# A change to a kernel

A Trainium2 kernel in Tile. Each change is traced through the code before it is run; then its result is given, and at the end why.

## The inputs

From the reference program:

~~~python
D_MODEL = 1024
BATCH = 1
SEQ = 512
DEPTH = 1
RET_HEADS = 4
RET_DK = 128
RET_DV = 256
RET_CHUNK = 128
DIFF_HEADS = 4
DIFF_DK = 128
DIFF_DV = 256
Q_BLOCK = 128
ROPE_THETA = 10000.0
N_GROUPS = 4
EXPERTS_PER_GROUP = 8
N_EXPERTS = 32
TOP_K = 2
D_EXPERT = 512
MOE_BLOCK = 128
EPS = 1e-6
RET_QK = 512
RET_V = 1024
DIFF_QK = 1024
DIFF_V = 1024
IN_OFFSETS = (512, 1024, 2048, 3072, 4096, 5120, 6144, 7168)
D_IN = 8192
kernel_name = "hybrid_retention_diffattn_hmoe_block"
_drawn_inputs = setup_inputs
def setup_inputs(seed: int = 0) -> dict:
    key = jax.random.key(seed)
    ks = jax.random.split(key, 24)
    f32 = jnp.float32
    D = D_MODEL
    def nrm(k, shape, scale):
        return jax.random.normal(k, shape, f32) * scale
    return {
        "x": nrm(ks[0], (BATCH, SEQ, D), 1.0),
        "c": nrm(ks[1], (BATCH, D), 1.0),
        "positions": jnp.broadcast_to(jnp.arange(SEQ, dtype=jnp.int32)[None, :], (BATCH, SEQ)),
        "w_ada": nrm(ks[2], (DEPTH, D, 6 * D), D ** -0.5),
        "b_ada": nrm(ks[3], (DEPTH, 6 * D), 0.02),
        "norm_mix": 1.0 + nrm(ks[4], (DEPTH, D), 0.02),
        "w_in": nrm(ks[5], (DEPTH, D, D_IN), D ** -0.5),
        "w_ret_o": nrm(ks[6], (DEPTH, RET_V, D), RET_V ** -0.5),
        "w_diff_o": nrm(ks[7], (DEPTH, DIFF_V, D), DIFF_V ** -0.5),
        "lam_q1": nrm(ks[8], (DEPTH, DIFF_DK), 0.1),
        "lam_k1": nrm(ks[9], (DEPTH, DIFF_DK), 0.1),
        "lam_q2": nrm(ks[10], (DEPTH, DIFF_DK), 0.1),
        "lam_k2": nrm(ks[11], (DEPTH, DIFF_DK), 0.1),
        "diff_norm": 1.0 + nrm(ks[12], (DEPTH, DIFF_DV), 0.02),
        "w_out": nrm(ks[13], (DEPTH, D, D), D ** -0.5),
        "norm_ffn": 1.0 + nrm(ks[14], (DEPTH, D), 0.02),
        "w_router_group": nrm(ks[15], (DEPTH, D, N_GROUPS), D ** -0.5),
        "b_router_group": nrm(ks[16], (DEPTH, N_GROUPS), 0.01),
        "w_router_expert": nrm(ks[17], (DEPTH, D, N_GROUPS * EXPERTS_PER_GROUP), D ** -0.5),
        "b_router_expert": nrm(ks[18], (DEPTH, N_GROUPS * EXPERTS_PER_GROUP), 0.01),
        "w_exp_gate": nrm(ks[19], (DEPTH, N_EXPERTS, D, D_EXPERT), D ** -0.5),
        "w_exp_up": nrm(ks[20], (DEPTH, N_EXPERTS, D, D_EXPERT), D ** -0.5),
        "w_exp_down": nrm(ks[21], (DEPTH, N_EXPERTS, D_EXPERT, D), D_EXPERT ** -0.5),
        "norm_final": 1.0 + nrm(ks[22], (D,), 0.02),
    }
def setup_inputs(seed=0):
    import zlib
    import numpy as np
    out = dict(_drawn_inputs(seed))
    spreads = {}
    factors = {'lam_q1': 3.713,
     'lam_k1': 4.359,
     'lam_q2': 3.756,
     'lam_k2': 3.045,
     'diff_norm': 13.147,
     'b_router_group': 131.974,
     'b_router_expert': 17.396,
     'norm_final': 22.296,
     'norm_ffn': 5.468}
    for name, (base, spread) in spreads.items():
        noise = np.random.default_rng([zlib.crc32(name.encode()), seed]).standard_normal(out[name].shape)
        drawn = base * np.exp(spread * noise) if base else spread * noise
        out[name] = __import__('jax').numpy.asarray(drawn.astype(out[name].dtype))
    for name, factor in factors.items():
        out[name] = (out[name] * factor).astype(out[name].dtype)
    return out
~~~

## The kernel

This version passes the check below. Parts that the changes do not touch are left out, as marked.

~~~python
from contextlib import ExitStack
import numpy as np
import concourse.bass as bass
from concourse import mybir
F32 = mybir.dt.float32
F32R = mybir.dt.float32r
BF16 = mybir.dt.bfloat16
I32 = mybir.dt.int32
U32 = mybir.dt.uint32
AF = mybir.ActivationFunctionType
ALU = mybir.AluOpType
AX = mybir.AxisListType
PSUM = bass.MemoryType.PSUM
DRAM = bass.MemoryType.DRAM
P = 128
D = 1024
S = 512
KD = D // P
NT = S // P
EPS = 1e-6
NEXP = 32
CAP = 64
NBLK = 18
NEG = -1e30
NMW4 = 2
NFIX = 4
BLOCKS = [[[0], [1]], [[2], [3]], [[4], None], [[5], None]]
BLOCKS += [[[p], [p + 1]] for p in range(6, 16, 2)]
BLOCKS += [[[p, p + 1], [p + 2, p + 3]] for p in range(16, NEXP, 4)]
NBIG, NMID = 2, 10
NB = len(BLOCKS)
ROWS = {"w_exp_gate": 4, "w_exp_up": 4, "w_exp_down": 2}
FACTOR = slice(6, 8)
EARLY = 3
SIDE_AT = 2, 4, 4, 5
SIDES = [[(j // 2, j % 2, i) for j in range(4) if SIDE_AT[j] == k for i in range(NT)] for k in range(KD)]
UNITS = [0, 1, 4, 9, 2, 5, 10, 3, 6, 11, 7, 8, 12]
ADA_STEP, ADA_WAIT = 3, 22
RET_WAITS = (4, (2, 5), 2), (3, (4, 6), 2)
DIFF_WAITS = (5, (2, 4, 4), 3), (5, (2, 4, 4), 0)
START_STEPS = (1, 2, 2, 2, 1)
ROTARY = (0, 0, 1, 1, 1)
ROWS_AT, COL_AT = 6, 12
TOP_PAD, RET_PAD, GATHER_PAD, MOE_PAD = 120, 96, 64, 8
LAMBDA_INIT = 0.8 - 0.6
TWO_PI = 2.0 * np.pi
C_IDENT = 0
C_INV, C_SIGN, C_ESLOT = 128, 129, 130
C_EGRP = C_ESLOT + NB
C_IOTAE = C_EGRP + 32
C_PIDX = C_IOTAE + 32
C_CBASE = C_PIDX + 1
C_CBASE2 = C_CBASE + 128
C_IOTA = C_CBASE2 + 128
C_MASK = C_IOTA + 512
C_END = C_MASK + 128
# ... lines 57 to 66 left out
        at = [h or halves[0] for h in halves]
# ... lines 68 to 81 left out
def pi_parts():
    parts, rest = [], TWO_PI
    for bits in (7, 7, 8):
        m, ex = np.frexp(rest)
        v = np.ldexp(np.floor(m * 2 ** bits), ex - bits)
        parts.append(float(v))
        rest = rest - v
    parts.append(float(np.float32(rest)))
    return parts
def block(x, k):
    return x.rearrange("s (q c j) -> s q j c", j=4, c=P)[:, k // 4, k % 4, :]
def hidden(x, k):
    return x.rearrange("s (q c j) -> s q j c", j=2, c=P)[:, k // 2, k % 2, :]
class Rows:
    def __init__(self, tiles):
        self.tiles = tiles
    def __getitem__(self, at):
        p, k, c = at
        return self.tiles[k // 4][p, k % 4, c]
def open_pool(tc, name, bufs=1, **kw):
    st = ExitStack()
    return st.enter_context(tc.tile_pool(name=name, bufs=bufs, **kw)), st.close
def block_kernel(tc, a, out):
    nc = tc.nc
    vec, act, pe, pool = nc.vector, nc.scalar, nc.tensor, nc.gpsimd
    def left(name, bufs=1):
        return open_pool(tc, name, bufs, side="left", reuse_waits="tile")
    def right(name, bufs=1):
        return open_pool(tc, name, bufs, side="right", reuse_waits="tile")
# ... lines 111 to 113 left out
    top.tile([P, TOP_PAD], F32, name="pad")
# ... lines 115 to 122 left out
    modrow = dram.tile([4, D], F32, name="modrow")
    cst = cp.tile([P, C_IOTA], F32, name="cst")
    ident = cst[:, C_IDENT:C_IDENT + P]
    ones = cp.tile([P, 1], F32, name="ones")
    vec.memset(ones, 1.0)
    mhalf = cp.tile([P, NT], F32, name="mhalf")
    vec.memset(mhalf, -0.5)
    magic = cp.tile([P, 3], F32, name="magic")
    for j, v in enumerate((12582912.0, -12582912.0, float(np.pi / 2))):
        vec.memset(magic[:, j:j + 1], v)
    def small(name, cols, dt=F32, p=cp, bufs=None):
        return p.tile([P, cols], dt, name=name, bufs=bufs)
    def split_kp(src, off):
        hi = wp.tile([P, 2, 512], F32R, name="whi", bufs=3)
        lo = wp.tile([P, 2, 512], F32R, name="wlo", bufs=3)
        act.copy(hi, src[:, off:off + 2, :])
        vec.tensor_sub(lo, src[:, off:off + 2, :], hi.bitcast(F32))
        return hi, lo
    def load_half(pieces, r0, rows):
        st = wp.tile([P, 4, 512], F32, name="wst", bufs=2)
        off = 0
        for src, c0, w in pieces:
            nc.sync.dma_start(st[:, 0:rows // P, off:off + w],
                              src[r0:r0 + rows, c0:c0 + w].rearrange("(k p) n -> p k n", p=P))
            off += w
        return st
    def load_group(pieces, kps=()):
        kps = list(kps)
        for kh in range(len(kps) // 2, 2):
            st = load_half(pieces, 512 * kh, 512)
            kps += [split_kp(st, 0), split_kp(st, 2)]
        return kps
    lanes = []
    def tick():
        for lane in list(lanes):
            if next(lane, 0) == 0:
                lanes.remove(lane)
    def drain(lane):
        while lane in lanes:
            tick()
# ... lines 163 to 177 left out
    def new_banks():
        return [pj.tile([P, S], F32, name="pj") for _ in range(4)]
    def group(pieces, dhi, dlo, transposed, needs=None, kps=()):
        kps = load_group(pieces, kps)
        banks = new_banks()
        for kp in range(4):
            if kp == 3:
                drain(needs)
            for b in range(4):
                products(banks[b], b, kp, kps[kp], dhi, dlo, transposed)
        return banks
    x4 = a["x"][0].rearrange("(i p) d -> p i d", p=P)
    rows = ap_.tile([32, P], F32, name="rows")
# ... lines 191 to 195 left out
    for i in range(NT):
        if i % 2 == 0:
            xp2 = ap_.tile([P, 2048], F32, name="wa", bufs=5)
# ... lines 199 to 201 left out
    posi = ap_.tile([P, S], I32, name="posi")
    lamv = ap_.tile([P, 4, P], F32, name="lamv")
    lamp = ap_.tile([P, 2, P], F32, name="lamp")
# ... lines 205 to 212 left out
    hhi, hlo = [Rows([hp.tile([P, 4, S], F32R, name=f"ew{j}") for j in js]) for js in (range(2), range(2, 4))]
    cosT = rot.tile([P, S], F32, name="cosT")
    sinT = rot.tile([P, S], F32, name="sinT")
    mod0 = small("mod0", 2 * KD)
    A1 = small("A1", KD)
    xhT = ap_.tile([P, KD, S], F32, name="xhT")
    w2hi = hla.tile([P, KD, S], F32R, name="xhi")
    w2lo = hla.tile([P, KD, S], F32R, name="xlo")
    ang = ap_.tile([P, S], F32, name="ang")
    kf = ap_.tile([P, S], F32, name="kf")
# ... lines 223 to 236 left out
    def lambda_columns():
        vec.tensor_mul(lamp[:, 0, :], lamv[:, 0, :], lamv[:, 1, :])
        vec.tensor_mul(lamp[:, 1, :], lamv[:, 2, :], lamv[:, 3, :])
        vec.reduce_sum(lams, lamp, axis=AX.X)
        act.activation(lame, lams, AF.Exp)
        vec.tensor_scalar(dnb, dnb, 1.0 - LAMBDA_INIT, None, op0=ALU.mult)
        vec.tensor_sub(nlam, lame[:, 1:2], lame[:, 0:1])
        vec.tensor_scalar(nlam, nlam, -LAMBDA_INIT, None, op0=ALU.add)
    first = (0, 512), (256, 768)
    NJ = len(START_STEPS)
    k0s = [sum(START_STEPS[:j]) for j in range(NJ)]
    was, wst = {}, {}
    sTb = ap_.tile([P, KD, 32], F32, name="sTb")
    sel = ap_.tile([P, 1], F32, name="sel")
    def load_step(j):
# ... lines 252 to 255 left out
        for kh in range(n):
            r = 1024 // n
            wa = ap_.tile([P, 2048], F32, name="wa", bufs=5).rearrange("p (k s n) -> p k s n", s=2, n=n * P)
# ... lines 259 to 264 left out
        st = wp.tile([P, 2, 2, 512], F32, name="wst", bufs=2)
# ... lines 266 to 271 left out
    def run(it):
        for _ in it:
            pass
    def merged(*its):
        its = list(its)
        while its:
            its = [it for it in its if next(it, 0) is None]
            yield
    def step_weights(j, gs=(0, 1)):
        n, k0 = START_STEPS[j], k0s[j]
        for g in gs:
            if g:
                h_, l_ = w2hi[:, k0:k0 + n, :], w2lo[:, k0:k0 + n, :]
            else:
                h_, l_ = [wp.tile([P, 2, 512], F32R, name=nm, bufs=3)[:, 0:n, :] for nm in ("whi", "wlo")]
            act.copy(h_, wst[j][:, g, 0:n, :])
            vec.tensor_sub(l_, wst[j][:, g, 0:n, :], h_.bitcast(F32))
            ws[j, g] = h_, l_
    ws = {}
    with tc.manual_schedule():
        act.activation(lame, ones.to_broadcast([P, 2]), AF.Silu)
        ps = pm.tile([P, S], F32, name="ps")
        pe.transpose(ps[:, 0:32], rows, ident[0:32, 0:32])
        trs = {k: pj.tile([P, S], F32, name="pj") for k in range(1, 6)}
        trs.update((k, pm.tile([P, S], F32, name="ps")) for k in (6, 0, 7))
        load_step(0)
        load_step(1)
        for i in range(NT):
            ss0 = ap_.tile([P, 1], F32, name="ss0", bufs=4)
            act.activation(xhT[:, 2 * i:2 * i + 2, :].rearrange("p a b -> p (a b)"), xts[i], AF.Square, accum_out=ss0)
            if i == 1:
                act.activation(sT, ps[:, 0:8], AF.Silu)
                vec.tensor_copy(cols, ps[:, 8:32])
                vec.tensor_copy(sTb, sT[:, :, None].to_broadcast([P, KD, 32]))
                vec.reduce_sum(sel, ident.rearrange("p (a b) -> p b a", b=32)[:, 0, :], axis=AX.X)
            pool.tensor_scalar(ss0, ss0, 1.0 / D, EPS, op0=ALU.mult, op1=ALU.add)
            pool.tensor_tensor(ss0, ss0, mhalf[:, 0:1], op=ALU.pow)
            vec.tensor_scalar(xts[i], xts[i], ss0, None, op0=ALU.mult)
            for k in (7, 1, 2, 3, 4, 0, 5, 6):
                pe.transpose(trs[k][:, i * P:(i + 1) * P], xts[i][:, k * P:(k + 1) * P], ident)
        for k in (7, 1, 2, 3):
            act.copy(xhT[:, k, :], trs[k])
        step_weights(0, (0,))
        vec.tensor_copy(xhT[:, 4, :], trs[4])
        banks = [[pj.tile([P, S], F32, name="pj") for _ in range(4)],
                 [pj.tile([P, S], F32, name="pj"), pm.tile([P, S], F32, name="ps"), pm.tile([P, S], F32, name="ps")]]
        psA = pm.tile([P, S], F32, name="ps")
        def mod_rows(j):
            n = START_STEPS[j]
            for k in range(KD):
                g = 32 * (k % 4)
                pe.matmul(psA[g:g + 32, 0:2 * n * P], sTb[:, k, :],
                          was[j][k * n // KD][:, k % (KD // n), :, :].rearrange("p s n -> p (s n)"),
                          start=(k < 4), stop=(k >= 4))
            rsum = ap_.tile([P, 512], F32, name="rsum", bufs=2)
            vec.tensor_copy(rsum[:, 0:2 * n * P], psA[:, 0:2 * n * P])
            return rsum
        def columns(j, rsum):
            n = START_STEPS[j]
            for c in range(2 * n):
                pe.matmul(psA[:, c:c + 1], rsum[:, c * P:(c + 1) * P], sel, start=True, stop=True)
        def part(j, bank, b, m, hi, lo):
            for kk in range(START_STEPS[j]):
                k = k0s[j] + kk
                w = (hi, lo, hi)[m][:, kk, b * P:(b + 1) * P]
                pe.matmul(bank, w, (hhi, hhi, hlo)[m][:, k, :], start=(k == 0 and m == 0), stop=(k == KD - 1 and m == 2))
        columns(0, mod_rows(0))
        rot = rotary_tables()
        for j in range(NJ):
            n, k0 = START_STEPS[j], k0s[j]
            ks = slice(k0, k0 + n)
            m0v = mod0.rearrange("p (s k) -> p s k", s=2)[:, :, ks]
            vec.tensor_add(m0v, psA[:, 0:2 * n].rearrange("p (s k) -> p s k", s=2),
# ... lines 345 to 353 left out
            if j == 0:
                step_weights(0, (1,))
                for k in (5, 6):
                    act.copy(xhT[:, k, :], trs[k])
            if j + 1 < NJ:
                step_weights(j + 1)
# ... lines 360 to 383 left out
    def rope(ps, name):
        sw = qk.tile([P, S], F32, name="sw", bufs=2)
        act.copy(sw[0:64, :], ps[64:128, :])
        act.copy(sw[64:128, :], ps[0:64, :])
        o = qk.tile([P, S], F32, name="qk", bufs=8)
        vec.tensor_mul(o, ps, cosT)
        pool.tensor_mul(sw, sw, sinT)
        vec.tensor_add(o, o, sw)
        return o
    def ada_rows():
        for s_ in range(4):
            lo_col = (2 + s_) * D
            acc = lp.tile([P, D], F32, name="acc")
            for k in range(KD):
                wa = lp.tile([P, D], F32, name="wa2", bufs=2)
# ... lines 399 to 407 left out
            ps = pm.tile([P, S], F32, name="ps")
            for j in range(4):
                pe.matmul(ps[32 * j:32 * j + 1, 0:256], ones, acc[:, j * 256:(j + 1) * 256], start=True, stop=True)
            brow = lp.tile([P, D], F32, name="wa2", bufs=2)[0:1]
            nc.sync.dma_start(brow, a["b_ada"][:, lo_col:lo_col + D])
# ... lines 413 to 417 left out
    def split_out(hi, lo, src):
        act.copy(hi, src)
        vec.tensor_sub(lo, src, hi.bitcast(F32))
    def split_product(out, l, r, start, stop):
        for j, (a_, b_) in enumerate(((0, 0), (0, 1), (1, 0))):
            pe.matmul(out, l[a_], r[b_], start=start and j == 0, stop=stop and j == 2)
    def gates(gcol, g):
        banks = group([(w_in, gcol + 512 * g, 512)], hhi, hlo, True)
        tg = qk.tile([P, NT, 512], F32, name="v", bufs=4)
        for j in range(4):
            act.activation(tg[:, j, :], banks[j], AF.Tanh, scale=0.5)
        return tg
    def branch_out(tgs, w_o, bhi, blo, needs, add):
        for g in range(2):
            banks = group([(w_o, 512 * g, 512)], bhi, blo, True, needs)
            if g == 0:
                yield
            for j in range(4):
                m = dp.tile([P, S], F32, name="m", bufs=2)
                vec.scalar_tensor_tensor(m, tgs[g][:, j, :], 1.0, banks[j], op0=ALU.add, op1=ALU.mult)
                for i in range(NT):
                    mi, mh, ml = m[:, i * P:(i + 1) * P], mg[i][:, 0, 4 * g + j, :], mg[i][:, 1, 4 * g + j, :]
                    if add:
                        vec.tensor_add(mi, mi, ml.bitcast(F32))
                        vec.tensor_add(mi, mi, mh.bitcast(F32))
                    act.copy(mh, mi)
                    vec.tensor_sub(ml, mi, mh.bitcast(F32))
    rp, rp_close = right("ret")
    dec = rp.tile([P, 4, S], F32, name="dec")
    nc.sync.dma_start(dec, a["dec"])
    OFF = (0, 512, 896, 1152)
    def head_rstd(ps, scale, pool_):
        jk = pool_.tile([P, 256], F32, name="jk", bufs=1)
        s1 = pool_.tile([P, 1], F32, name="s1", bufs=4)
        act.activation(jk, ps, AF.Square, accum_out=s1)
        vec.tensor_scalar(s1, s1, scale / 256.0, scale * EPS, op0=ALU.mult, op1=ALU.add)
        pool.tensor_tensor(s1, s1, mhalf[:, 0:1], op=ALU.pow)
        return s1
    class RetentionHead:
        def __init__(self, h, q, k, v, rg2):
            self.h, self.q, self.k = h, q, k
            cs = slice(256 * (h % 2), 256 * (h % 2) + 256)
            self.v, self.rg2 = [t[:, :, cs] for t in v], rg2[:, :, cs]
            self.st, self.ro = None, {}
        def scores(self, c):
            if c == 0:
                self.st = [rp.tile([P, 1280], F32R, name=name, bufs=2) for name in ("st", "stl")]
            n = S - c * P
            ps = pm.tile([P, S], F32, name="ps")
            pe.matmul(ps[:, 0:n], self.k[:, c * P:(c + 1) * P], self.q[:, c * P:S], start=True, stop=True)
            vec.tensor_mul(ps[:, 0:n], ps[:, 0:n], dec[:, self.h, 0:n])
            split_out(*[t[:, OFF[c]:OFF[c] + n] for t in self.st], ps[:, 0:n])
        def values(self, i):
            po = pm.tile([P, S], F32, name="ps")
            for c in range(i + 1):
                o0 = OFF[c] + (i - c) * P
                split_product(po[:, 0:256], [t[:, o0:o0 + P] for t in self.st], [t[:, c, :] for t in self.v],
                              c == 0, c == i)
            r = head_rstd(po[:, 0:256], 4.0, rp)
            self.ro[i] = rp.tile([P, 256], F32, name="ro", bufs=2)
            vec.scalar_tensor_tensor(self.ro[i], po[:, 0:256], r, self.rg2[:, i, :], op0=ALU.mult, op1=ALU.mult)
        def turn(self, i):
            turn_out(self.ro[i], rohi, rolo, self.h, i)
    def turn_out(o, hi, lo, h, i):
        pt = pm.tile([P, S], F32, name="ps")
        for j in range(2):
            pe.transpose(pt[:, j * P:(j + 1) * P], o[:, j * P:(j + 1) * P], ident)
        split_out(hi[:, 2 * h:2 * h + 2, i * P:(i + 1) * P], lo[:, 2 * h:2 * h + 2, i * P:(i + 1) * P],
                  pt[:, 0:256].rearrange("p (j t) -> p j t", j=2))
# ... lines 487 to 508 left out
    bank = pm.tile([P, S], F32, name="ps")
    for k in range(KD):
        for m, (l, r) in enumerate(((w2hi[:, k, 384:512], hhi[:, k, :]), (w2hi[:, k, 384:512], hlo[:, k, :]),
                                    (w2lo[:, k, 384:512], hhi[:, k, :]))):
            pe.matmul(bank, l, r, start=(k == 0 and m == 0), stop=(k == KD - 1 and m == 2))
    rohi = hla.tile([P, KD, S], F32R, name="xhi")
    rolo = hla.tile([P, KD, S], F32R, name="xlo")
# ... lines 516 to 518 left out
    for hp_i in range(2):
        qt, kt = qkt[hp_i][0:2], qkt[hp_i][2:4]
        banks = group([(w_in, 1024 + 512 * hp_i, 512)], hhi, hlo, False, kps=() if hp_i else kps)
        v = [qk.tile([P, NT, 512], F32R, name="v", bufs=4) for _ in range(2)]
# ... lines 523 to 526 left out
        rg2 = rp.tile([P, NT, 512], F32, name="rg2")
        for i in range(NT):
            tg = rp.tile([P, 512], F32, name="tg", bufs=1)
# ... lines 530 to 539 left out
    rp.tile([P, RET_PAD], F32, name="pad")
# ... lines 541 to 544 left out
    for name, cols, bufs in (("m", S, 2), ("pt", S, 3), ("rows2", 4 * P, 1), ("jk", 2 * P, 1), ("od", 2 * P, 2)):
        dp.tile([P, cols], F32, name=name, bufs=bufs)
    for name in ("aT", "aTl"):
        dp.tile([P, S], F32R, name=name, bufs=2)
    mg = [hlb.tile([P, 2, KD, P], F32R, name=f"mg{i}") for i in range(NT)]
    rows2 = dp.tile([6, 4 * P], F32, name="rows2")
# ... lines 551 to 555 left out
    ps = pm.tile([P, S], F32, name="ps")
    for j in range(4):
        pe.transpose(ps[:, 6 * j:6 * j + 6], block(rows2, j), ident[0:6, 0:6])
    cols2 = ps[:, 0:24].rearrange("p (j s q) -> p j s q", j=4, s=3)
    sh2v, A2v = [t.rearrange("p (q j) -> p j q", j=4) for t in (sh2, A2)]
# ... lines 561 to 563 left out
    def slots(pool_, *places):
        return [(pool_, j) for j in range(*places)]
# ... lines 566 to 568 left out
    def wtile(dt=F32):
        if w_early:
            state["n"] += 1
            return w_early.pop(0)
        p, j = wslots[state["n"] % len(wslots)]
        state["n"] += 1
        return p.tile([P, 4, 512], dt, name=f"ew{j}")
    def load_in(srcs):
        ws = [{} for _ in srcs]
        for kp in range(KD // 4):
            for w, src in zip(ws, srcs):
                for name in ("w_exp_gate", "w_exp_up"):
                    w[name, kp] = wtile()
                    nc.sync.dma_start(w[name, kp].rearrange("p j n -> p (j n)"), src(name)[:, kp, :])
        return ws
    def load_down(srcs):
        ws = [[] for _ in srcs]
        for k in range(2):
            for w, src in zip(ws, srcs):
                w.append(wtile())
                nc.sync.dma_start(w[k].rearrange("p j n -> p (j n)"), src("w_exp_down")[:, k, :])
        return ws
    def fixed(e):
        return lambda name: a[name][0, e].rearrange("(q p j) n -> p q (j n)", p=P, j=ROWS[name])
    def chosen(reg):
        at = bass.ds(reg, 1)
        return lambda name: a[name][0, at].rearrange("e (q p j) n -> p (e q) (j n)", p=P, j=ROWS[name])
    dohi = hla.tile([P, KD, S], F32R, name="xhi")
    dolo = hla.tile([P, KD, S], F32R, name="xlo")
    SCL = float(P ** -0.5)
    class DiffHead:
        def __init__(self, h, q, k, v):
            self.h, self.q, self.k = h, q, k
            self.v = [t[:, :, 256 * (h % 2):256 * (h % 2) + 256] for t in v]
            self.pr, self.aT, self.od = {}, {}, {}
        def scores(self, b):
            n = (b + 1) * P
            pr, rc = [], []
            for c in range(2):
                ps = pm.tile([P, S], F32, name="ps")
                pe.matmul(ps[:, 0:n], self.q[c][:, b * P:(b + 1) * P], self.k[c][:, 0:n], start=True, stop=True)
                vec.tensor_add(ps[:, b * P:n], ps[:, b * P:n], maskneg)
                mx = dp.tile([P, 1], F32, name="mx", bufs=4)
                vec.reduce_max(mx, ps[:, 0:n], axis=AX.X)
                vec.tensor_scalar(mx, mx, -SCL, None, op0=ALU.mult)
                pt = dp.tile([P, S], F32, name="pt", bufs=3)
                sm = dp.tile([P, 1], F32, name="sm", bufs=4)
# ... lines 616 to 625 left out
        def turn_probs(self, b):
            n = (b + 1) * P
            ps = pm.tile([P, S], F32, name="ps")
            for c in range(b + 1):
                pe.transpose(ps[:, c * P:(c + 1) * P], self.pr[b][:, c * P:(c + 1) * P], ident)
            self.aT[b] = [dp.tile([P, S], F32R, name=name, bufs=2) for name in ("aT", "aTl")]
            split_out(self.aT[b][0][:, 0:n], self.aT[b][1][:, 0:n], ps[:, 0:n])
        def values(self, b):
            po = pm.tile([P, S], F32, name="ps")
            for c in range(b + 1):
                split_product(po[:, 0:256], [t[:, c * P:(c + 1) * P] for t in self.aT[b]],
                              [t[:, c, :] for t in self.v], c == 0, c == b)
            r = head_rstd(po[:, 0:256], 1.0, dp)
            self.od[b] = dp.tile([P, 256], F32, name="od", bufs=2)
            vec.scalar_tensor_tensor(self.od[b], po[:, 0:256], r, dnb, op0=ALU.mult, op1=ALU.mult)
        def turn(self, b):
            turn_out(self.od[b], dohi, dolo, self.h, b)
    for hp_i in range(2):
        qs, ks = [], []
        for j in range(2):
            h = 2 * hp_i + j
            banks = group([(w_in, 3072 + 256 * h, 256), (w_in, 4096 + 256 * h, 256)], hhi, hlo, True)
            r = [rope(banks[i], "dq") for i in range(4)]
            qs.append(r[0:2])
# ... lines 650 to 652 left out
        v = [qk.tile([P, NT, 512], F32R, name="v", bufs=4) for _ in range(2)]
# ... lines 654 to 658 left out
    tgs = [gates(7168, g) for g in range(2)]
    out_steps = branch_out(tgs, a["w_diff_o"][0], dohi, dolo, lane, True)
    next(out_steps)
    w_first = load_in([fixed(0)])
# ... lines 663 to 671 left out
    for name, cols in (("G", NT * P), ("xs", D), ("xT", D), ("oht", P)):
        gp.tile([P, cols], F32, name=name, bufs=1)
    gp.tile([P, GATHER_PAD], F32, name="pad")
    hh2, hh2_close = left("h2")
    rt, rt_close = right("router")
    mw1, mw1_close = left("mw1")
    hl4 = mw1.tile([P, 4, 512], F32R, name="ew2")
    hi4, lo4 = hl4[:, 0:2, :], hl4[:, 2:4, :]
    wslots += slots(mw1, 2)
    w_early += [mw1.tile([P, 4, 512], F32, name=f"ew{j}") for j in range(2)]
    x1 = xp.tile([P, NT, D], F32, name="x1")
    iota = xp.tile([P, S], F32, name="iota")
    g2b = xp.tile([P, D], F32, name="g2b")
    x1hi = hh2.tile([P, NT, D], F32R, name="x1hi")
    x1lo = hh2.tile([P, NT, D], F32R, name="x1lo")
    g1b = rt.tile([P, D], F32, name="g1b")
    tms = [rt.tile([P, 512], F32, name=f"tm{j}") for j in range(2)]
    wr = rt.tile([P, KD, 36], F32, name="wr")
    br = rt.tile([P, 36], F32, name="br")
    nc.scalar.dma_start(g1b, modrow[0].partition_broadcast(P))
    wrv = wr.rearrange("p (q j) n -> p q j n", j=4)
    for q in range(KD // 4):
        rs = slice(4 * P * q, 4 * P * q + 4 * P)
        nc.scalar.dma_start(wrv[:, q, :, 0:4], a["w_router_group"][0, rs].rearrange("(p j) n -> p j n", j=4))
        nc.scalar.dma_start(wrv[:, q, :, 4:36], a["w_router_expert"][0, rs].rearrange("(p j) n -> p j n", j=4))
    nc.scalar.dma_start(br[:, 0:4], a["b_router_group"][0].partition_broadcast(P))
    nc.scalar.dma_start(br[:, 4:36], a["b_router_expert"][0].partition_broadcast(P))
    nc.scalar.dma_start(iota, a["cst"][:, C_IOTA:C_IOTA + 512])
    nc.scalar.dma_start(g2b, modrow[3].partition_broadcast(P))
    tri = rt.tile([P, P], BF16, name="tri")
    vec.tensor_scalar(tri, iota[:, 0:P], cst[:, C_PIDX:C_PIDX + 1], None, op0=ALU.is_gt)
    oneb = rt.tile([P, P], BF16, name="oneb")
    vec.memset(oneb, 1.0)
    base = rt.tile([P, NEXP], BF16, name="base")
    vec.tensor_scalar(base, cst[:, C_IOTAE:C_IOTAE + NEXP], float(512 // P), None, op0=ALU.mult)
    iotae = cst[:, C_IOTAE:C_IOTAE + NEXP]
    onef = rt.tile([P, KD, P], F32, name="x1T", bufs=2)[:, 0, :]
    wsh = rt.tile([P, KD, P], F32, name="x1T", bufs=2)[:, :, 0:36]
    wsum = rt.tile([P, 36], F32, name="wsum")
    def router_weights():
        vec.memset(onef, 1.0)
        vec.tensor_mul(wsh, wr, sh2[:, :, None].to_broadcast([P, KD, 36]))
        vec.reduce_sum(wsum, wsh.rearrange("p k n -> p n k"), axis=AX.X)
        vec.tensor_mul(wr, wr, A2[:, :, None].to_broadcast([P, KD, 36]))
    def router_bias():
        ps = pm.tile([P, S], F32, name="ps")
        pe.matmul(ps[:, 0:36], onef, wsum, start=True, stop=True)
        vec.tensor_add(br, br, ps[:, 0:36])
    aux = cp.tile([P, NT, 8], F32R, name="aux")
    dcode = cp.tile([P, 2, NT], F32, name="dcode")
    gl = rt.tile([P, NT, 8], F32, name="gl")
    vec.memset(gl, -3e38)
    cnts = cp.tile([P, NEXP], F32, name="cnts")
    efs = cp.tile([P, NT, 2], F32, name="efs")
    order = cp.tile([P, NEXP], I32, name="order")
    Ms = [rt.tile([P, NEXP], BF16, name=f"M{i}") for i in range(NT)]
    for i in range(NT):
        vec.tensor_scalar(aux[:, i, 0:1], cst[:, C_PIDX:C_PIDX + 1], float(i * P), None, op0=ALU.add)
    def add_out(i, g, bank, c0=0, n=512):
        gs = slice(512 * g + c0, 512 * g + c0 + n)
        tm = tms[i % 2][:, c0:c0 + n]
        vec.scalar_tensor_tensor(tm, bank[:, c0:c0 + n], 0.5, g1b[:, gs], op0=ALU.mult, op1=ALU.mult)
        vec.tensor_add(x1[:, i, gs], x1[:, i, gs], tm)
    def sm_(name, cols=1, dt=F32):
        keep = {"s1": 4, "gs": 4, "den": 4, "wx": 4, "g8": 3, "e8": 3, "oh": 3, "rj": 1, "el": 1}
        return rt.tile([P, cols], dt, name=name, bufs=keep.get(name, 2))
    class Chunk:
        def __init__(self, i):
            self.i = i
            self.bank = pj.tile([P, S], F32, name="pj")
            self.ss = sm_("ss", 2)
            self.xT = None
        def project(self, *kpis):
            for kp in kpis:
                products(self.bank, self.i, kp, kps[kp], mghi, mglo, False)
        def residual(self, halves=1):
            for j in range(halves):
                add_out(self.i, 1, self.bank, 512 // halves * j, 512 // halves)
        def square(self, g):
            jk = rt.tile([P, S], BF16, name="jk2", bufs=1)
            act.activation(jk, x1[:, self.i, 512 * g:512 * g + 512], AF.Square, accum_out=self.ss[:, g:g + 1])
            if g:
                self.s1 = sm_("s1")
                pool.tensor_tensor(self.s1, self.ss[:, 0:1], self.ss[:, 1:2], op=ALU.add)
                pool.tensor_scalar(self.s1, self.s1, 1.0 / D, EPS, op0=ALU.mult, op1=ALU.add)
                pool.tensor_tensor(self.s1, self.s1, mhalf[:, 0:1], op=ALU.pow)
        def split(self, g):
            i, gs = self.i, slice(512 * g, 512 * g + 512)
            act.copy(x1hi[:, i, gs], x1[:, i, gs])
            pool.tensor_sub(x1lo[:, i, gs], x1[:, i, gs], x1hi[:, i, gs].bitcast(F32))
        def turn(self, g):
            if g == 0:
                self.xT = rt.tile([P, KD, P], F32, name="x1T", bufs=2)
            ps = pm.tile([P, S], F32, name="ps")
            for q in range(4):
                k = 4 * g + q
                pe.transpose(ps[:, q * P:(q + 1) * P], block(x1[:, self.i, :], k), ident)
            act.copy(self.xT[:, 4 * g:4 * g + 4, :], ps.rearrange("p (k t) -> p k t", k=4))
        def logits(self, g):
            if g == 0:
                self.pl = pm.tile([P, S], F32, name="ps")
            for k in range(4 * g, 4 * g + 4):
                pe.matmul(self.pl[0:36, 0:P], wr[:, k, :], self.xT[:, k, :], start=(k == 0), stop=(k == KD - 1))
            if g:
                self.lT = rt.tile([36, P], F32, name="lT", bufs=1)
                act.copy(self.lT, self.pl[0:36, 0:P])
        def turn_logits(self):
            pl = pm.tile([P, S], F32, name="ps")
            pe.transpose(pl[:, 0:36], self.lT, ident[0:36, 0:36])
            vec.scalar_tensor_tensor(gl[:, self.i, 0:4], pl[:, 0:4], self.s1, br[:, 0:4], op0=ALU.mult, op1=ALU.add)
            self.L = sm_("L", NEXP)
            vec.scalar_tensor_tensor(self.L, pl[:, 4:36], self.s1, br[:, 4:36], op0=ALU.mult, op1=ALU.add)
        def choose(self):
            i, ef = self.i, efs[:, self.i, :]
# ... lines 786 to 813 left out
        def count(self):
            i = self.i
            self.pr = pm.tile([P, S], F32, name="ps")
            pe.matmul(self.pr[:, 0:NEXP], oneb, base, start=True, stop=False)
            for q in range(i + 1):
                pe.matmul(self.pr[:, 0:NEXP], tri if q == i else oneb, Ms[q], start=False, stop=(q == i))
        def codes(self):
            i = self.i
            rj = sm_("rj", 2 * NEXP).rearrange("p (k e) -> p k e", k=2)
            vec.tensor_mul(rj, self.oh, self.pr[:, None, 0:NEXP].to_broadcast([P, 2, NEXP]))
            yield
            vec.reduce_sum(dcode[:, :, i], rj, axis=AX.X)
            yield
        def exps(self):
            ngm = sm_("ngm", 2)
            vec.tensor_scalar(ngm[:, 0:1], self.g8[:, 0:1], -1.0, None, op0=ALU.mult)
            vec.tensor_scalar(ngm[:, 1:2], self.e8[:, 0:1], -1.0, None, op0=ALU.mult)
            ge = sm_("ge", 4)
            self.gs, self.den, self.wx = sm_("gs"), sm_("den"), sm_("wx", 2)
            act.activation(ge, gl[:, self.i, 0:4], AF.Exp, bias=ngm[:, 0:1], accum_out=self.gs)
            act.activation(self.wx, self.e8[:, 0:2], AF.Exp, bias=ngm[:, 1:2], accum_out=self.den)
        def factor(self):
            i = self.i
            vec.tensor_copy(aux[:, i, 6:7], self.s1)
            vec.tensor_sub(aux[:, i, 7:8], self.s1, aux[:, i, 6:7].bitcast(F32))
        def weights(self):
            i = self.i
            vec.tensor_copy(aux[:, i, 1:2], efs[:, i, 0:1])
            vec.tensor_mul(self.den, self.den, self.gs)
            vec.reciprocal(self.den, self.den)
            vec.tensor_scalar(self.wx, self.wx, self.den, None, op0=ALU.mult)
            vec.tensor_copy(aux[:, i, 2:4], self.wx)
            vec.tensor_sub(aux[:, i, 4:6], self.wx, aux[:, i, 2:4].bitcast(F32))
# ... lines 847 to 864 left out
    def g_tile():
        return gp.tile([P, NT, P], F32R, name="G")
    def row_tile():
        return gp.tile([P, KD, P], F32, name="xT")
    class Gather:
        def __init__(self, codes, aux, table, esl, pa, pt, G):
            self.codes, self.aux, self.table, self.esl, self.pa, self.pt = codes, aux, table, esl, pa, pt
            self.G = G
            self.ax = gp.tile([P, 8], F32, name="ax", bufs=3)
        def build_chunk(self, i):
            tmp = gp.tile([P, P], F32, name="oht", bufs=1)
            vec.tensor_scalar(tmp, self.table, self.codes[:, 0, i:i + 1], None, op0=ALU.is_equal)
            yield
            vec.scalar_tensor_tensor(self.G[:, i, :], self.table, self.codes[:, 1, i:i + 1], tmp,
                                     op0=ALU.is_equal, op1=ALU.add)
            yield
        def build(self):
            for i in range(NT):
                run(self.build_chunk(i))
            return self
        def side_product(self, i, cols):
            if i == 0:
                self.pf = self.pt()
            pe.matmul(self.pf[:, cols], self.G[:, i, :], self.aux[:, i, cols], start=(i == 0), stop=(i == NT - 1))
        def factors(self):
            vec.tensor_copy(self.ax[:, 6:8], self.pf[:, 6:8])
            self.s1 = gp.tile([P, 1], F32, name="sl1", bufs=1)
            vec.tensor_add(self.s1, self.ax[:, 6:7], self.ax[:, 7:8])
        def product(self, ps, i, nh):
            ns = slice(512 * nh, 512 * nh + 512)
            for j, hx in enumerate((x1hi, x1lo)):
                pe.matmul(ps, self.G[:, i, :], hx[:, i, ns],
                          start=(i == 0 and j == 0), stop=(i == NT - 1 and j == 1))
        def scaled(self, ps, nh):
            if nh == 0:
                self.xs = gp.tile([P, D], F32, name="xs", bufs=1)
            xs = self.xs[:, 512 * nh:512 * nh + 512]
            if nh == 0:
                act.activation(xs, ps, AF.Identity, scale=self.s1)
            else:
                vec.tensor_scalar(xs, ps, self.s1, None, op0=ALU.mult)
        def unit(self, nh, i):
            if i == 0:
                self.ps = self.pa()
            self.product(self.ps, i, nh)
            if nh == 0:
                self.side_product(i, slice(0, 8))
            if i == NT - 1:
                if nh == 0:
                    self.factors()
                self.scaled(self.ps, nh)
                if nh == 0:
                    self.sides()
        def turn(self, xT):
            self.xT = xT
            for j in range(2):
                pt = self.pt() if j == 0 else self.pa()
                for q in range(4):
                    k = 4 * j + q
                    pe.transpose(pt[:, q * P:(q + 1) * P], block(self.xs, k), ident)
                for q in range(4):
                    k = 4 * j + q
                    if j:
                        vec.tensor_scalar(xT[:, k, :], pt[:, q * P:(q + 1) * P], A2[:, k:k + 1], sh2[:, k:k + 1],
                                          op0=ALU.mult, op1=ALU.add)
                    else:
                        act.activation(xT[:, k, :], pt[:, q * P:(q + 1) * P], AF.Identity,
                                       scale=A2[:, k:k + 1], bias=sh2[:, k:k + 1])
        def sides(self):
            ax = self.ax
            vec.tensor_copy(ax[:, 0:6], self.pf[:, 0:6])
            w2 = gp.tile([P, 2], F32, name="w2", bufs=1)
            vec.tensor_add(w2, ax[:, 2:4], ax[:, 4:6])
            sl = gp.tile([P, 2], F32, name="sl", bufs=1)
            vec.tensor_tensor(sl[:, 0:1], ax[:, 1:2], self.esl, op=ALU.is_equal)
            vec.tensor_tensor(sl[:, 1:2], ax[:, 1:2], self.esl, op=ALU.not_equal)
            vec.tensor_mul(w2, w2, sl)
            self.w = gp.tile([P, 1], F32, name="ws", bufs=2)
            vec.tensor_add(self.w, w2[:, 0:1], w2[:, 1:2])
            self.tok = ax[:, 0:1]
        def all(self, xT):
            pss = [self.pa() for _ in range(2)]
            for i in range(NT):
                for nh in range(2):
                    self.product(pss[nh], i, nh)
                self.side_product(i, slice(0, 8))
            self.factors()
            for nh in range(2):
                self.scaled(pss[nh], nh)
            self.turn(xT)
            self.sides()
            return self
# ... lines 957 to 959 left out
    sts = [load_half([(a["w_out"][0], 512, 512)], 512 * kh, 512) for kh in range(2)]
    act.copy(hi4, sts[1][:, 2:4, :])
    pool.tensor_sub(lo4, sts[1][:, 2:4, :], hi4.bitcast(F32))
    with tc.manual_schedule(engines={mybir.EngineType.DVE}):
# ... lines 964 to 974 left out
    with tc.manual_schedule():
        ch = [Chunk(i) for i in range(NT)]
        g0 = Gather(dcode, aux, cst[:, C_CBASE:C_CBASE + 2 * CAP], cst[:, C_ESLOT:C_ESLOT + 1],
                    lambda: pm.tile([P, S], F32, name="ps"), lambda: pm.tile([P, S], F32, name="ps"), g_tile())
# ... lines 979 to 1010 left out
        pss = [pj.tile([P, S], F32, name="pj") for _ in range(2)]
        b, c = ch[NT - 2:]
        def gather(i, *nhs):
            for nh in nhs:
                g0.product(pss[nh], i, nh)
                if nh:
                    g0.side_product(i, FACTOR)
# ... lines 1018 to 1025 left out
        def rest():
            yield from b.codes()
            yield from g0.build_chunk(b.i)
            b.factor()
            yield
            c.factor()
            yield
# ... lines 1033 to 1036 left out
        pc = pm.tile([P, S], F32, name="ps")
        for q in range(NT):
            pe.matmul(pc[:, 0:NEXP], oneb, Ms[q], start=(q == 0), stop=(q == NT - 1))
        act.copy(cnts, pc[:, 0:NEXP])
        run(c.codes())
        run(g0.build_chunk(c.i))
# ... lines 1043 to 1067 left out
    for name, cols in (("ct", 512), ("sg", 512), ("yt", D), ("hTm", 256), ("tab", P)):
        mk.tile([P, cols], F32, name=name, bufs=1)
    mk.tile([P, MOE_PAD], F32, name="pad")
    places = slots(mw1, 2, 3) + slots(mw2, 5) + slots(mw3, 4) + slots(mw4, NMW4)
    tiles = {(p, j): p.tile([P, 4, 512], F32, name=f"ew{j}") for p, j in places}
# ... lines 1073 to 1078 left out
    def bank(name, bufs=1):
        return qa.tile([P, S], F32, name=name, bufs=bufs)
    banks2 = (lambda: bank("pa", 4)), (lambda: bank("pt", 1))
    def gather_unit(b):
        p0 = BLOCKS[b][0][0]
        dg = mk.tile([P, 2, NT], F32, name="dg", bufs=2)
        code, ax = (dcode, aux) if p0 < NFIX else (pcode, paux)
        vec.tensor_scalar(dg, code, -512.0 * p0, None, op0=ALU.add)
        if BLOCKS[b][1] is None:
            table = iota[:, 0:P]
        else:
            table = cst[:, C_CBASE2:C_CBASE2 + 2 * CAP] if len(BLOCKS[b][0]) == 2 else cbase
        return Gather(dg, ax, table, cst[:, C_ESLOT + b:C_ESLOT + b + 1], *banks2, g_tile()).build()
    class Expert:
        def __init__(self, g, h, ws):
            self.g, self.h, self.ws = g, h, ws
            self.n = 64 // len(ws)
            self.gu = bank("gu", 2)
        def unit(self, k):
            n = self.n
            for j, name in enumerate(("w_exp_gate", "w_exp_up")):
                for q, w in enumerate(self.ws):
                    r, c = 64 * j + n * q, 64 * self.h + n * q
                    pe.matmul(self.gu[r:r + n, :], self.g.xT[:, k, c:c + n], w[name, k // 4][:, k % 4, :],
                              start=(k == 0), stop=(k == KD - 1))
            if k == KD - 1:
                self.sg = mk.tile([64, 512], F32, name="sg", bufs=1)
                act.activation(self.sg, self.gu[0:64, :], AF.Silu)
                vec.tensor_mul(self.sg, self.sg, self.gu[64:P, :])
        def turn(self):
            pt = bank("pt", 1)
            for k in range(4):
                pe.transpose(pt[:, k * 64:(k + 1) * 64], hidden(self.sg, k), ident[0:64, 0:64])
            self.hT = mk.tile([P, 4, 64], F32, name="hTm", bufs=1)
            act.copy(self.hT, pt[:, 0:256].rearrange("p (k t) -> p k t", k=4))
        def down(self, ws, yt):
            py, n = bank("py", 1), self.n
            for k in range(4):
                for nh in range(2):
                    for q, w in enumerate(ws):
                        r = 64 * nh + n * q
                        pe.matmul(py[r:r + n, :], self.hT[:, k, n * q:n * q + n], w[k // 2][:, 2 * (k % 2) + nh, :],
                                  start=(k == 0), stop=(k == 3))
            r = slice(64 * self.h, 64 * self.h + 64)
            for nh in range(2):
                ns = slice(512 * nh, 512 * nh + 512)
                vec.scalar_tensor_tensor(yt[r, ns], py[64 * nh:64 * nh + 64, :], self.g.w[r], g2b[r, ns],
                                         op0=ALU.mult, op1=ALU.mult)
    class Combine:
        def __init__(self, yt, tok, whole):
            self.ct = mk.tile([P, 512], F32R, name="ct", bufs=1)
            vec.tensor_scalar(self.ct, iota, tok, None, op0=ALU.is_equal)
            self.yt, self.ys = yt, {}
            self.split(0, gp.tile([P, 2, 512], F32R, name="xs", bufs=1))
            if whole:
                self.split(1, wtile(F32R)[:, 0:2, :])
        def split(self, nh, y):
            yt = self.yt[:, 512 * nh:512 * nh + 512]
            act.copy(y[:, 0, :], yt)
            vec.tensor_sub(y[:, 1, :], yt, y[:, 0, :].bitcast(F32))
            self.ys[nh] = y
        def products(self, po, nh, i, start):
            for j in range(2):
                pe.matmul(po, self.ct[:, i * P:(i + 1) * P], self.ys[nh][:, j, :], start=start and j == 0, stop=(j == 1))
        def unit(self, nh, i):
            ns = slice(512 * nh, 512 * nh + 512)
            po = bank("pa", 4)
            self.products(po, nh, i, True)
            vec.tensor_add(x1[:, i, ns], x1[:, i, ns], po)
            if i == NT - 1 and 1 not in self.ys:
                self.split(1, gp.tile([P, 2, 512], F32R, name="xs", bufs=1))
    place = mk.tile([P, NEXP], F32, name="place")
    pcode = cp.tile([P, 2, NT], F32, name="pcode")
    paux = cp.tile([P, NT, 8], F32R, name="paux")
    def order_experts():
        n = NEXP - NFIX
        key = mk.tile([P, NEXP], F32, name="key")
        vec.scalar_tensor_tensor(key, cnts, float(NEXP), iotae, op0=ALU.mult, op1=ALU.add)
        t = mk.tile([P, D], F32, name="yt", bufs=1)
# ... lines 1158 to 1169 left out
        mv = mk.tile([P, NT, 2], F32, name="mv")
# ... lines 1171 to 1175 left out
    lst = mk.tile([P, 2, NBLK], F32, name="lst")
    ids = mk.tile([P, NBLK + 1], I32, name="ids")
    def block_list():
        t4 = gp.tile([P, P], F32, name="oht", bufs=1).rearrange("p (j e) -> p j e", j=4)
        cap, n, *cum = [t4[:, j, :] for j in range(4)]
        vec.tensor_scalar(cap, place, float(NFIX), float(CAP), op0=ALU.is_ge, op1=ALU.mult)
# ... lines 1182 to 1185 left out
        vec.tensor_scalar(cap, cap, float(CAP), None, op0=ALU.add)
        left = mk.tile([P, NEXP], F32, name="key")
        vec.tensor_sub(left, cnts, cap)
        vec.tensor_scalar(n, left, 0.0, None, op0=ALU.is_gt)
# ... lines 1190 to 1197 left out
        for b in range(0, NBLK, m):
            t = mk.tile([P, m, NEXP], F32, name="ct")
            bs = cst[:, C_IOTAE + b:C_IOTAE + b + m]
            def per_expert(x):
                return x[:, None, :].to_broadcast([P, m, NEXP])
            eb, c0 = lst[:, 0, b:b + m], lst[:, 1, b:b + m]
            cb = mk.tile([P, m], F32, name="cb")
# ... lines 1205 to 1216 left out
    def gather_blocks(lst):
        tab = mk.tile([P, P], F32, name="tab")
        es = mk.tile([P, 1], F32, name="es")
        for h in range(2):
            r = slice(64 * h, 64 * h + 64)
            vec.tensor_scalar(tab[:, r], iota[:, 0:64], lst[:, 1, h:h + 1], None, op0=ALU.add)
            vec.tensor_copy(es[r], lst[r, 0, h:h + 1])
        return Gather(dcode, aux, tab, es, *banks2, g_tile()).build()
    def listed(ids, h):
        return lambda: chosen(nc.values_load(ids[0:1, h:h + 1], engines=(mybir.EngineType.SP,),
                                             min_val=0, max_val=NEXP - 1))
    def run_experts(units, hook=None, first=None):
# ... lines 1229 to 1232 left out
        for e in range(len(srcs) + 1):
# ... lines 1234 to 1264 left out
            if prev:
                if srcs[e - 1]:
                    w2 = load_down(prev_src)
                if prev.h == 0:
                    yt = mk.tile([P, D], F32, name="yt", bufs=1)
# ... lines 1270 to 1280 left out
    def x1_half(i, j):
        return x1[:, i, 512 * j:512 * j + 512]
    def finish(half, combined=None):
# ... lines 1284 to 1286 left out
        s1 = [mk.tile([P, 1], F32, name="fs1", bufs=4) for _ in range(NT)]
        def write(i, j):
            vec.scalar_tensor_tensor(o[i][:, j, :], half(i, j), s1[i], nfb[:, j, :], op0=ALU.mult, op1=ALU.mult)
            nc.sync.dma_start(out[0, i * P:(i + 1) * P, 512 * j:512 * j + 512], o[i][:, j, :])
        for i in range(NT):
            ss = mk.tile([P, 2], F32, name="fss", bufs=2)
# ... lines 1293 to 1302 left out
        def __init__(self):
            self.parts = {}
            for i in range(NT):
                t = wtile(F32R)
                for j in range(2):
                    self.parts[i, j] = t[:, 2 * j:2 * j + 2, :]
                    act.copy(self.parts[i, j][:, 0, :], x1_half(i, j))
                    vec.tensor_sub(self.parts[i, j][:, 1, :], x1_half(i, j), self.parts[i, j][:, 0, :].bitcast(F32))
            self.banks = {}
        def start(self, *us):
            for u in us:
                i, j = divmod(u, 2)
                name, bufs = ("pa", 4) if u < 4 else ("gu", 2) if u < 6 else ("pt", 1) if u < 7 else ("py", 1)
                self.banks[i, j] = bank(name, bufs)
                for q in range(2):
                    pe.matmul(self.banks[i, j], identr, self.parts[i, j][:, q, :], start=(q == 0), stop=False)
        def unit(self, i, j):
            self.cy.products(self.banks[i, j], j, i, False)
            if (i, j) == (0, 1):
                self.start(7)
    def unit(b):
        return (lambda: gather_unit(b)), [half and [(lambda e=e: fixed(e)) if e < NFIX else listed(order, e)
                                                    for e in half] for half in BLOCKS[b]]
    def hook(e):
        if e == 0:
            order_experts()
        if e == 6:
            block_list()
    identr = mk.tile([P, P], F32R, name="tab")
# ... lines 1332 to 1341 left out
    with tc.If(nblk > 0, preferred_fallthrough_block=False):
        with tc.For_i(0, nblk, 2):
# ... lines 1344 to 1346 left out
            for t in (lst[:, 0, :], lst[:, 1, :], ids):
                t2 = mk.tile([P, NBLK], t.dtype, name="shift")
# ... lines 1349 to 1364 left out
_OUT = ((1, S, D), "float32")
def kernel(**inputs):
# ... lines 1367 to 1372 left out
    for name, arr in list(inputs.items()) + [("cst", cst), ("dec", dec)]:
        arr = np.ascontiguousarray(arr)
        arrays[f"in_{name}_dram"] = arr
        args[name] = nc.dram_tensor(f"in_{name}_dram", arr.shape, mybir.dt.from_np(arr.dtype),
                                    kind="ExternalInput").ap()
    out = nc.dram_tensor("out_0_dram", _OUT[0], mybir.dt.from_np(np.dtype(_OUT[1])),
# ... lines 1379 to 1384 left out
~~~

## The check

Each version is built for the chip and then run in the instruction-level simulator with its race detector on. The run must end, and the outputs must be finite and agree with the reference within bounds. A version can fail by a data race, a semaphore race, a deadlock, NaN or inf, wrong values, a read of memory that it has not written, or a refusal by the build. The simulator fills memory that was never written with NaN and refuses most reads of bytes that still belong to an earlier tile. Tile gives a tile its slot at its first write; tiles of one tag take their slots in the order in which the code first writes them, while other ready work may be reordered; a deadlock over slots is found when the kernel is built. The race detector takes semaphore waits and drains, with what follows from them, as order. Queue order serves between TensorE's matmuls and transposes, except in the row-tile case below; on another engine it does not order a compute instruction's write after an earlier compute instruction's read, whatever the distance. It also counts as data races, when nothing orders them, two engines on one PSUM bank and 32-partition quadrant, reads included; two matmuls from different row tiles of one tiling mode into one bank and quadrant; and two Pool instructions in which different Q7 cores both read or both write the same 16 partitions, the cores being counted from each operand's start partition. A wait on an engine's compute instruction covers its earlier compute instructions. Most reads of SBUF or PSUM bytes last written under another tensor's name are refused, padding included.

## Change 1, to the kernel above

~~~diff
--- before.py
+++ after.py
@@ -771,13 +771,17 @@
             if g == 0:
                 self.pl = pm.tile([P, S], F32, name="ps")
             for k in range(4 * g, 4 * g + 4):
-                pe.matmul(self.pl[0:36, 0:P], wr[:, k, :], self.xT[:, k, :], start=(k == 0), stop=(k == KD - 1))
+                r = 64 * (k % 2)
+                pe.matmul(self.pl[r:r + 36, 0:P], wr[:, k, :], self.xT[:, k, :], start=(k < 2), stop=(k >= KD - 2))
             if g:
-                self.lT = rt.tile([36, P], F32, name="lT", bufs=1)
-                act.copy(self.lT, self.pl[0:36, 0:P])
+                self.lT = rt.tile([100, P], F32, name="lT", bufs=1)
+                for r in (0, 64):
+                    act.copy(self.lT[r:r + 36], self.pl[r:r + 36, 0:P])
         def turn_logits(self):
             pl = pm.tile([P, S], F32, name="ps")
-            pe.transpose(pl[:, 0:36], self.lT, ident[0:36, 0:36])
+            for r in (0, 64):
+                rs = slice(r, r + 36)
+                pe.matmul(pl[:, 0:36], self.lT[rs], ident[rs, rs], start=(r == 0), stop=(r > 0))
             vec.scalar_tensor_tensor(gl[:, self.i, 0:4], pl[:, 0:4], self.s1, br[:, 0:4], op0=ALU.mult, op1=ALU.add)
             self.L = sm_("L", NEXP)
             vec.scalar_tensor_tensor(self.L, pl[:, 4:36], self.s1, br[:, 4:36], op0=ALU.mult, op1=ALU.add)
~~~

### Trace

1. The diff, hunk by hunk.
- `logits`, matmul loop: output moves from `self.pl[0:36, 0:P]` to `self.pl[r:r + 36, 0:P]`, `r = 64 * (k % 2)`; flags become `start=(k < 2)`, `stop=(k >= KD - 2)`. Pool `pm`, tag "ps", one bank.
- `logits`, evacuation: `lT` grows from [36, 128] to [100, 128] fp32 (pool `rt`, `bufs=1`); two `act.copy` calls, partitions 0:36 and 64:100.
- `turn_logits`: one `pe.transpose` becomes two fp32 matmuls into `pl[:, 0:36]`, operands `self.lT[rs]` and `ident[rs, rs]`, `rs` = 0:36 then 64:100, `start=(r == 0)`.

2. Logits loop by hand. g=0: k=0 r=0 start; k=1 r=64 start; k=2 r=0; k=3 r=64. g=1: k=4 r=0; k=5 r=64; k=6 r=0 stop; k=7 r=64 stop. `wr[:, k, :]` is [128, 36] and `self.xT[:, k, :]` is [128, 128], so each output is [36, 128] fp32, 512 bytes per partition, inside one 2 KiB bank. Output starts 0 and 64 are legal column tile positions.

3. Does the start at k=1 clear the written-bits of the k=0 group? The Trainium skill, "PSUM — Partial Sum Buffer", states that a first matmul clears the bank only on the quadrants it writes, ⌈M/32⌉·32 partitions from the output's first partition. With M=36 that is 64 partitions: k=0 covers 0..63 (quadrants 0, 1), k=1 covers 64..127 (quadrants 2, 3). The regions are disjoint, so k=2, 4, 6 add onto k=0 and k=3, 5, 7 onto k=1.

4. Do these eight matmuls collide? All operands span partitions 0..127, so they share row tile 0 and differ only in column tile, on disjoint quadrants. TensorE queue order serves here.

5. Evacuation. `act.copy(self.lT[0:36], self.pl[0:36, 0:P])` and `act.copy(self.lT[64:100], self.pl[64:100, 0:P])` read only partitions written in step 2, after k=7, with Tile's wait from TensorE to ScalarE. Both are ScalarE reads of PSUM with fp32 writes to SBUF, to disjoint partitions. Partitions 36..63 of `lT` stay unwritten; `turn_logits` reads only `self.lT[rs]` for 0:36 and 64:100, so the gap is never touched. The tile takes 512 bytes per partition as before, since a tile with fewer partitions reserves its bytes on all 128: space is unchanged.

6. Values of the turn. A matmul computes `lhsT.T @ rhs`. r=0: `lT[0:36]` is K=36 by M=128, `ident[0:36, 0:36]` is K=36 by N=36, output [128, 36] holding the even-k partial sum transposed. r=64: `ident[64:100, 64:100]` is the diagonal block of the identity at `cst[:, C_IDENT:C_IDENT + P]`, again a 36 by 36 identity, and both operands start at partition 64. With `start=False` it adds the odd-k sum onto bits set by r=0 over columns 0..35. Executed in order, the sum equals the old eight-term logit up to fp32 rounding.

7. Placement of the two turn matmuls in the array. The Trainium skill, "TensorE: Matmul & The Clock Gate", states that the row of the tile position comes from where the operands start in SBUF, and that matmuls in distinct row groups run concurrently, starting a few nanoseconds apart. First matmul: operands at partition 0, 36 rows, row groups 0 and 1, tile (0, 0). Second: operands at partition 64, 36 rows, row groups 2 and 3, tile (64, 0). Both have K=36, M=128, N=36, hence one tiling mode. Both write `pl[:, 0:36]`: the same bank, partitions 0..127, all four quadrants, the same 144 bytes per partition.

8. Is anything ordering the pair? The loop issues them back to back with no instruction of another engine between them. Tile gives two TensorE instructions queue order only, and leaves writes from different row tiles into one bank to the author; one `pm.tile` serves both here. `start` and `stop` set accumulation flags and are no wait. The Trainium skill, "PSUM — Partial Sum Buffer", states that row tiles may not access one bank at once and that software must synchronise them. Could the wait on the second `act.copy` help? It orders ScalarE before the second matmul, and that copy does not depend on the first matmul, so no chain links the pair. The check names exactly this case as a data race.

9. Remaining places. The two `vec.scalar_tensor_tensor` reads of `pl[:, 0:4]` and `pl[:, 4:36]` wait on the last matmul, which covers the earlier one. Reuse of the single `lT` slot by chunks 1 to 3 waits on both readers through the tile release. The number of "ps" tiles is unchanged. The call order of `logits` and `turn_logits` lies in lines left out and is not relied upon.

10. Weighing. Shapes, start partitions, flags, space and written bytes close in steps 2 to 6, so the build should accept the kernel; a refusal remains a small possibility. The unordered pair of steps 7 and 8 occurs at the first `turn_logits` call on every schedule. The forecast is a data race between the two row-tile matmuls into the bank of `pl`.

Verdict before the run: it fails with a data race (chance of passing: 6 in 100).

### Result

The version failed with a data race.

~~~text
PsumBankConflict: PSUM bank conflict (core 0): PE WRITE(ps_5039) and the earlier PE WRITE(ps_5039) both use PSUM bank 5, partitions 0-31, and nothing orders them: the earlier instruction is PE instruction #2581 and engine PE is only synchronized with PE instructions through #2570. PSUM collision: two Tensor Engine matmuls from different row tiles (stationary operands at SBUF partitions 0 and 64, tiling mode 64x128) write the same PSUM bank quadrant (partitions 0-127 and 0-127) without ordering. The PE array runs different row tiles of one tiling mode concurrently; on trn2 this is NRT error 1004 (PSUM_COLLISION) at 4 or more fp32 columns per matmul and silently wrong sums at 1-2 columns.
Prior Instruction I-5040 :  PE Matmult wait:S[Activation_49]>=411 out=[dt.float32@ps_5039_set:[[512, 128], [1, 36]]] in=[dt.float32@cst_86_set:[[464, 36], [1, 36]], dt.float32@lT_5019_set:[[128, 36], [1, 128]]] start_tensor_calc=True stop_tensor_calc=False tile_size=(64, 128) tile_position=(0, 0)  update:S[PE_49]++1
Current Instruction I-5041 :  PE Matmult wait:S[Activation_49]>=412 out=[dt.float32@ps_5039_set:[[512, 128], [1, 36]]] in=[dt.float32@cst_86_set+29760:[[464, 36], [1, 36]], dt.float32@lT_5019_set+8192:[[128, 36], [1, 128]]] start_tensor_calc=False stop_tensor_calc=True tile_size=(64, 128) tile_position=(64, 0)  update:S[PE_49]++1
~~~

## Trying a fix

Steps 7 and 8 found this: I-5040 at tile position (0, 0) and I-5041 at (64, 0) write `ps_5039`, bank 5, while PE is ordered only through #2570, before #2581. One row tile must serve the turn, so the halves are added before it.

~~~diff
--- before.py
+++ after.py
@@ -775,12 +775,10 @@
                 pe.matmul(self.pl[r:r + 36, 0:P], wr[:, k, :], self.xT[:, k, :], start=(k < 2), stop=(k >= KD - 2))
             if g:
-                self.lT = rt.tile([100, P], F32, name="lT", bufs=1)
-                for r in (0, 64):
-                    act.copy(self.lT[r:r + 36], self.pl[r:r + 36, 0:P])
+                self.lT = rt.tile([36, P], F32, name="lT", bufs=1)
+                act.copy(self.lT, self.pl[0:36, 0:P])
+                vec.tensor_add(self.lT, self.lT, self.pl[64:100, 0:P])
         def turn_logits(self):
             pl = pm.tile([P, S], F32, name="ps")
-            for r in (0, 64):
-                rs = slice(r, r + 36)
-                pe.matmul(pl[:, 0:36], self.lT[rs], ident[rs, rs], start=(r == 0), stop=(r > 0))
+            pe.transpose(pl[:, 0:36], self.lT, ident[0:36, 0:36])
             vec.scalar_tensor_tensor(gl[:, self.i, 0:4], pl[:, 0:4], self.s1, br[:, 0:4], op0=ALU.mult, op1=ALU.add)
             self.L = sm_("L", NEXP)
~~~

The even and odd sums stay in two column tiles. `tensor_add` waits for the copy through `lT`, so the two engines read the bank in turn, and one transpose writes `pl`. Its SBUF input at partition 0 and PSUM input at 64 match the `self.sg` multiply in `Expert`. No tile is added. The new VectorE instruction in the manual order and the changed rounding of the logits, which could move a close choice of expert, are small risks. Chance of passing: 90 in 100.

The patched version passed the check.

The pass confirms that the alternating logit matmuls, the in-place add and the single transpose are accepted together; no hunk was tested alone, and the patched version was not run on a chip. The patch cures the fault and gives up the two-matmul turn. "One row tile must serve the turn" is too strong: two matmuls into separate banks, added afterwards, would also avoid it. The printed code shows no other place to mend.

## Why change 1 failed

The message and the Trainium skill, "PSUM — Partial Sum Buffer", give the rule: matmuls from different row tiles of one tiling mode may not write one bank and quadrant unless software orders them. Before the change, one `pe.transpose` with operands at partition 0 was the only writer of `pl`. With 36 columns a chip would be harmed whenever the pair overlaps (not run).

The trace in hindsight. Steps 7 and 8 decided it, and they hold: two row tiles of one tiling mode, one bank, and no chain from the first matmul to the second. The result settles the doubt of step 10 about a refusal: the kernel was built and ran to the pair. The disjoint quadrants of steps 3 and 4 recur in the patched version, which passed. Step 6's values for the two-matmul turn were shown by neither run. Step 10's "at the first `turn_logits` call" is not shown by the message, which does not name the chunk.

To carry over. When the SBUF operands of two matmuls of one tiling mode start in different row tiles (partitions 0 and 64 here), check whether they write the same PSUM bank and quadrant, and if so whether a wait or an explicit drain orders them. TensorE queue order and `start`/`stop` flags do not order different row tiles of one tiling mode.
